# A change to a kernel

A Trainium2 kernel in raw Bass. Each change is traced through the code before it is run; then its result is given, and at the end why.

## The inputs

From the reference program:

~~~python
D_MODEL = 1024
BATCH = 1
SEQ = 256
DEPTH = 2
N_MIXERS = 3
D_PLE = 256
NORM_EPS = 1e-6
Q_BLOCK = 128
NEG_INF = -1e30
MLA_HEADS = 16
MLA_Q_RANK = 384
MLA_KV_RANK = 256
MLA_NOPE = 64
MLA_ROPE = 32
MLA_V = 64
ROPE_THETA = 10000.0
DIL_PATTERNS = ((128, 1), (512, 4), (2048, 16))
DIL_GROUPS = len(DIL_PATTERNS)
DIL_HEADS = 16
DIL_HEAD_DIM = 64
REL_BUCKETS = 32
REL_MAX_DIST = 2048
FOX_HEADS = 16
FOX_HEAD_DIM = 64
D_FF = -(-8 * D_MODEL // (3 * 256)) * 256
HEAD_DIM = 64
N_MIX_HEADS = D_MODEL // HEAD_DIM
CONV_WIDTH = D_MODEL // 4
CONV_GROUPS = CONV_WIDTH // HEAD_DIM
RET_HEADS = (N_MIX_HEADS - CONV_GROUPS) // 2
MOBA_HEADS = N_MIX_HEADS - CONV_GROUPS - RET_HEADS
RET_WIDTH = RET_HEADS * HEAD_DIM
MOBA_WIDTH = MOBA_HEADS * HEAD_DIM
IN_COLS = 4 * RET_WIDTH + 3 * MOBA_WIDTH + 3 * CONV_WIDTH
CONV_K = 3
RET_CHUNK = 128
MOBA_BLOCK = 256
MOBA_TOPK = 3
MOBA_Q_CHUNK = 16
REL_MAX_DIST_2 = 128
ROPE_BASE = 10000.0
DN_ALPHA = (2.0 * DEPTH) ** 0.25
def setup_inputs(seed=0):
    out = dict(first_inputs(seed))
    for name, value in second_inputs(seed + 1).items():
        if name != "x":
            out[name + "_2"] = value
    return out
def setup_inputs(seed=0):
    import zlib
    import numpy as np
    out = dict(_drawn_inputs(seed))
    spreads = {}
    factors = {'rel_bias_2': 4.709}
    for name, (base, spread) in spreads.items():
        noise = np.random.default_rng([zlib.crc32(name.encode()), seed]).standard_normal(out[name].shape)
        drawn = base * np.exp(spread * noise) if base else spread * noise
        out[name] = jnp.asarray(drawn.astype(out[name].dtype))
    for name, factor in factors.items():
        out[name] = (out[name] * factor).astype(out[name].dtype)
    return out
~~~

## The kernel

This version passes the check below. Parts that the changes do not touch are left out, as marked.

~~~python
from contextlib import ExitStack, contextmanager
import math
import numpy as np
import concourse.bass as bass
from concourse import mybir
F32 = mybir.dt.float32
F32R = mybir.dt.float32r
I32 = mybir.dt.int32
BF16 = mybir.dt.bfloat16
ALU = mybir.AluOpType
ACT = mybir.ActivationFunctionType
AX = mybir.AxisListType
P = 128
SEQ = 256
# ... lines 15 to 19 left out
BANK = 512
# ... lines 21 to 29 left out
MLA_GROUP = 4
MLA_STEPS = 16 // MLA_GROUP
DIL = ((128, 1), (512, 4), (2048, 16))
NG = len(DIL)
PAIRS = 8
# ... lines 35 to 45 left out
PROJ_N, FFN_OUT_N = KT // 2, FT // 2
# ... lines 47 to 49 left out
STAGES = (
# ... lines 51 to 53 left out
    ("w_dil", PAIRS, DIL_WIDTHS),
# ... lines 55 to 64 left out
C_MLA = 3
# ... lines 66 to 69 left out
C_TAIL1 = C_DIL + PAIRS * 6
# ... lines 71 to 75 left out
C_OUT = tuple(c + FT for c in C_IN)
# ... lines 77 to 120 left out
def build(nc, x, pT, positions, inv_freq, gain_fm, gain_rows, onehot, rel_table, rel_table_2, causal, decay,
# ... lines 122 to 126 left out
    with ctx:
        def sb(name, shape, dt=F32, at=ctx):
            return at.enter_context(nc.sbuf_tensor(name, shape, dt))
        def sem(name):
            return ctx.enter_context(nc.semaphore(name))
# ... lines 132 to 145 left out
        gains = sb("gains", [P, len(GAINED), KT])
        fconv = sb("fconv", [P, 2, FT, 3])
        mconv = sb("mconv", [P, 2, 2, 3])
        rcos = sb("rcos", [P, TB, HD // 2])
        rsin = sb("rsin", [P, TB, HD // 2])
        pos_i = sb("pos_i", [P, TB], I32)
        pos_f = sb("pos_f", [P, TB])
        inv_f = sb("inv_f", [P, ROPE // 2])
        cos_p = sb("cos_p", [P, TB, ROPE // 2])
        sin_p = sb("sin_p", [P, TB, ROPE // 2])
        stat = sb("stat", [P, 3 * TB])
        bn6 = sb("bn6", [P, TB, 2, 6])
        mv = sb("mv", [P, TB, 2])
        var = sb("var", [P, 2 * RH])
        rstd = sb("rstd", [P, 2 * RH])
        newton = sb("newton", [P, 2 * RH])
        nhalf = sb("nhalf", [P, 2 * RH])
        mean12 = sb("mean12", [P, 2 * RH])
        nmax = sb("nmax", [P, 2 * RH])
        rsum = sb("rsum", [P, 2 * RH])
        rinv = sb("rinv", [P, 2 * RH])
        rsum_q = sb("rsum_q", [P, 2, MLA_GROUP])
        rinv_q = sb("rinv_q", [P, 2, MLA_GROUP])
        phase = sb("phase", [P, 40])
        lanes = sb("lanes", [P, 2, LANES, SEQ])
        with ExitStack() as part:
            ht_hi = sb("ht_hi", [P, FT, SEQ], F32R, part)
            ht_lo = sb("ht_lo", [P, FT, SEQ], F32R, part)
            rb_ffn = sb("rb_ffn", [P, SEQ], F32, part)
            rest = sb("rest", [P, LANES, 2, SEQ], F32, part)
        with ExitStack() as part:
            oneh = sb("oneh", [BUCKETS + 1, NG + 1, SPAN], F32, part)
            brow = sb("brow", [32 + RH, NG + 1, SPAN], F32, part)
            ang = sb("ang", [P, 3, TB, ROPE // 2], F32, part)
            a_rows = sb("a_rows", [P, TB, MLA_A], F32, part)
            k_rot = sb("k_rot", [P, TB, ROPE], F32, part)
            rtmp = sb("rtmp", [P, 4, TB, MLA_GROUP, ROPE // 2], F32, part)
            q_rows = sb("q_rows", [P, TB, MLA_GROUP, MLA_HD], F32, part)
            k_rows = sb("k_rows", [P, TB, MLA_GROUP, MLA_HD], F32, part)
            v_rows = sb("v_rows", [P, 2, TB, MLA_GROUP, MLA_V], F32, part)
            qT = sb("qT", [MLA_HD, MLA_GROUP, SEQ], F32, part)
            kT = sb("kT", [MLA_HD, MLA_GROUP, SEQ], F32, part)
            prob0 = sb("prob0", [P, MLA_GROUP * CAUSAL_W], F32, part)
            probT0 = sb("probT0", [P, MLA_GROUP * 3, P], F32, part)
            over0 = sb("over0", [P, BANK], F32, part)
            table = sb("table", [BUCKETS + 1, heads_all], F32, part)
        with ExitStack() as part:
            dqk = sb("dqk", [P, 2, NG, 2, SEQ], F32, part)
            dv = sb("dv", [P, 2, TB, NG, 2, HD], F32, part)
            dbias = sb("dbias", [P, 2, 2, 3 * NG * P], F32, part)
# ... lines 196 to 202 stand in the diff
            sc2 = sb("sc2", [P, RH, CAUSAL_W], F32, part)
            dec = sb("dec", [P, RH, CAUSAL_W], F32, part)
            mqk = sb("mqk", [P, RH // 2, 2, SEQ], F32, part)
            mvr = sb("mvr", [P, TB, RH, HD], F32, part)
            mbias = sb("mbias", [P, RH, CAUSAL_W], F32, part)
        probT2 = mbias[:, :, :].rearrange("p h k -> p (h k)").rearrange("p (j q) -> p j q", q=P)
        first_rows = t1[:, :, :].rearrange("p b f -> p (b f)").rearrange("p (k b f) -> p k b f", b=TB, f=2 * P)
        gate, conv = lanes[:, 0], lanes[:, 1]
        d_rest = lanes[:, :, :, :].rearrange("p a l t -> p (a l t)").rearrange("p (u h t) -> p u h t", h=2, t=SEQ)
        cv = lanes[:, :, :, :].rearrange("p a l t -> p (a l t)")[:, 0:4 * SEQ].rearrange("p (b f t) -> p b f t", b=2, f=2)
        def by_head(a, k):
            return a.rearrange("p (h k) -> p h k", k=k)
        psum = ctx.enter_context(nc.psum_tensor("psum", [P, 8, BANK], F32))
        flat = psum[:, :, :].rearrange("p b n -> p (b n)")
        logits = psum[:, 2:2 + RH, 0:CAUSAL_W]
        near, far = slice(0, P), slice(P, CAUSAL_W)
        ret_stats = psum[:, 2, RW:RW + 6 * RH].rearrange("p (k n) -> p k n", n=2 * RH)
        def y_rows(y, tb):
            return flat[:, y_at(*y)[tb] * BANK:y_at(*y)[tb] * BANK + D]
        staging = (gate, conv)
        unused = [s.rearrange("p a t -> p (a t)").bitcast(BF16)[:, 0:D] for s in staging]
        def table_of(tab, turns, t, kt):
            return tab[:, turns.index(t), kt:kt + 1]
        landed = [sem(f"landed{s}") for s in range(SLOTS)]
        piece_in = [sem(f"piece{k}_in") for k in range(len(PIECES))]
        piece_hi = sem("piece_hi")
        piece_lo = sem("piece_lo")
        a0_ready = sem("a0_ready")
        hi_split = sem("hi_split")
        lo_split = sem("lo_split")
        chunk_used = sem("chunk_used")
        const_in = sem("const_in")
        p_in = sem("p_in")
        x_in = [sem(f"x{tb}_in") for tb in range(TB)]
        ident_in = sem("ident_in")
        gains_in = sem("gains_in")
        g_in = [sem("g0_in"), sem("g1_in")]
        bias_src_in = sem("bias_src_in")
        table_set = sem("table_set")
        bias_made = sem("bias_made")
        brow_out = sem("brow_out")
        rows_stored = sem("rows_stored")
        tiles_stored = sem("tiles_stored")
        dbias_in = [sem("dbias0_in"), sem("dbias1_in")]
        mbias_in = sem("mbias_in")
        dec_in = sem("dec_in")
        rows_ready = sem("rows_ready")
        rows_made = sem("rows_made")
        rows_copied = sem("rows_copied")
        rows_turned = sem("rows_turned")
        y0_ready = sem("y0_ready")
        y_half_ready = sem("y_half_ready")
        r_ready = sem("r_ready")
        r_turned = sem("r_turned")
        ra_ready = sem("ra_ready")
        turned = sem("turned")
        turned_hi = sem("turned_hi")
        xt_ready = sem("xt_ready")
        squared = sem("squared")
        h_squared = sem("h_squared")
        rest_ready = sem("rest_ready")
        gate_ready = sem("gate_ready")
        conv_ready = sem("conv_ready")
        hidden_ready = sem("hidden_ready")
        sig_ready = sem("sig_ready")
        gate0_ready = sem("gate0_ready")
        p_hi_ready = sem("p_hi_ready")
        p_ready = sem("p_ready")
        a_copied = sem("a_copied")
        ang_ready = sem("ang_ready")
        sincos = sem("sincos")
        q_copied = sem("q_copied")
        heads_copied = sem("heads_copied")
        roped = sem("roped")
        q_turned = sem("q_turned")
        k_turned = sem("k_turned")
        k_copied = sem("k_copied")
        k_roped = sem("k_roped")
        q_ready = sem("q_ready")
        k_ready = sem("k_ready")
        scored = sem("scored")
        maxed = sem("maxed")
        exped = sem("exped")
        sums_inverted = sem("sums_inverted")
        sums_spread = sem("sums_spread")
        over_ready = sem("over_ready")
        o_scaled = sem("o_scaled")
        p_turned = sem("p_turned")
        pt_ready = sem("pt_ready")
        o_summed = sem("o_summed")
        o_hi = sem("o_hi")
        ot_ready = sem("ot_ready")
        dqk_copied = sem("dqk_copied")
        d_copied = sem("d_copied")
        d_rest_ready = sem("d_rest_ready")
# ... lines 298 to 305 stand in the diff
        d_hi = sem("d_hi")
        d_ready = sem("d_ready")
        ret_copied = sem("ret_copied")
        mqk_copied = sem("mqk_copied")
        mv_copied = sem("mv_copied")
        cv_copied = sem("cv_copied")
        ret_roped = sem("ret_roped")
        ret_turned = sem("ret_turned")
        rqk_ready = sem("rqk_ready")
        ret_scored = sem("ret_scored")
        ret_decayed = sem("ret_decayed")
        ret_summed = sem("ret_summed")
        ret_gated = sem("ret_gated")
        ret_centered = sem("ret_centered")
        ret_squared = sem("ret_squared")
        m_scored = sem("m_scored")
        m_maxed = sem("m_maxed")
        m_exped = sem("m_exped")
        m_probs = sem("m_probs")
        m_turned = sem("m_turned")
        m_pt = sem("m_pt")
        m_summed = sem("m_summed")
        m_hi = sem("m_hi")
        m_ready = sem("m_ready")
        cv_begun = sem("cv_begun")
        cv_ready = sem("cv_ready")
        dve_step = sem("dve_step")
        stored = sem("stored")
        block = ctx.enter_context(nc.Block())
        @block.sync
        def _(sp):
            def load_x(tb):
                sp.dma_start(h[:, tb, :], x[tb * P:(tb + 1) * P, :]).then_inc(x_in[tb], 16)
            def stream(name, i, u, c):
                width = STAGE_WIDTHS[name][u]
                off = sum(STAGE_WIDTHS[name][:u])
                if c >= SLOTS:
                    sp.wait_ge(chunk_used, c - SLOTS + 1)
                src = weights[name][i, :, off:off + width]
                sp.dma_start(raw[:, c % SLOTS, 0:width], src).then_inc(landed[c % SLOTS], 16)
            def load_piece(k):
                c, at, n, _ = PIECES[k]
                sp.dma_start(raw[:, c, at:at + n], weights["w_mla_a"][0, :, c * W + at:c * W + at + n]).then_inc(piece_in[k], 16)
            load_x(0)
            sp.dma_start(ident[:, :], identity).then_inc(ident_in, 16)
            sp.dma_start(gains[:, :, :], gain_fm).then_inc(gains_in, 16)
            load_piece(0)
            load_piece(1)
            load_x(1)
            for k in range(2, len(PIECES)):
                load_piece(k)
# ... lines 357 to 384 left out
        def _(pool):
            for k, (c, at, n, _) in enumerate(PIECES):
# ... lines 387 to 396 left out
        def _(pe):
# ... lines 398 to 417 left out
            def rows_product(c, cols, kts, lhs, banks, first, last, t=None):
                hi, lo = chunk(c, cols)
                for tb in range(TB):
                    tok = slice(tb * P, (tb + 1) * P)
                    for j, kt in enumerate(kts):
                        arrive(t, tb, kt)
                        ins = split_x(banks[tb], lhs[0][:, kt, tok], lhs[1][:, kt, tok], hi[:, j, :], lo[:, j, :],
                                      first and j == 0, last and j == len(kts) - 1)
                ins.then_inc(chunk_used, 1)
            def begin(t, cs, cols, part):
                last = len(cs) - 1
                views = []
                for k, c in enumerate(cs):
                    if k == last:
# ... lines 432 to 434 left out
                for k, view in enumerate(views):
# ... lines 436 to 476 left out
            def paired_product(c, banks, second=lambda: None):
# ... lines 478 to 480 left out
                for half, (f, both) in enumerate(parts):
# ... lines 482 to 498 left out
            def wide_block(tb, m, hi, lo, n, lhs, at, down=False, midway=None):
                tok = slice(tb * P, (tb + 1) * P)
                dst = [psum[:, at[tb] + nb, :] for nb in range(2)]
                col = [slice(nb * BANK, (nb + 1) * BANK) for nb in range(2)]
                for j in range(2):
# ... lines 504 to 508 left out
                    for nb in range(2):
                        mm(dst[nb], a_hi, hi[:, j, col[nb]], start, False)
                    for nb in range(2):
                        mm(dst[nb], a_hi, lo[:, j, col[nb]], False, False)
                    for nb in range(2):
                        ins = mm(dst[nb], a_lo, hi[:, j, col[nb]], False, stop)
                return ins
            def half_block(tb, hi, lo, n, lhs, at, down, midway=None):
                tok = slice(tb * P, (tb + 1) * P)
                for nb in range(2):
                    if nb == 1 and midway is not None:
                        midway()
                    dst, col = psum[:, at[tb] + nb, :], slice(nb * BANK, (nb + 1) * BANK)
                    for j in range(2):
                        kt = (0 if down else 2 * (n - 1)) + j
                        a_hi, a_lo = lhs[0][:, kt, tok], lhs[1][:, kt, tok]
                        mm(dst, a_hi, hi[:, j, col], False, False)
                        mm(dst, a_hi, lo[:, j, col], False, False)
                        ins = mm(dst, a_lo, hi[:, j, col], False, j == 1)
# ... lines 528 to 530 left out
            def wide_end(c, n, lhs, at, then, late, down=False, ready=lambda k: None):
# ... lines 532 to 541 left out
                for k, view in enumerate(views):
# ... lines 543 to 552 left out
            def turn_tiles(t, tb, src, wait=False):
                for k, (b, bank, kts) in enumerate(turn_parts(t, tb)):
                    if wait:
                        pe.wait_ge(rows_ready, rows_of(t, tb, k))
                    for n, kt in enumerate(kts):
# ... lines 558 to 607 left out
            def piece(k):
                return lambda kt: pe.wait_ge(piece_lo, 1 + max(p for p, (c, _, _, first) in enumerate(PIECES) if c == k and first <= kt))
            def a_product(c, cols, kts, at, first, last):
                hi, lo = chunk(c, cols)
                arrived = piece(c)
                for tb in range(TB):
                    tok = slice(tb * P, (tb + 1) * P)
                    for j, kt in enumerate(kts):
                        arrived(j)
                        arrive(T_MLA, tb, kt)
                        ins = split_x(psum[:, at[tb], 0:cols], xt_hi[:, kt, tok], xt_lo[:, kt, tok], hi[:, j, :], lo[:, j, :],
                                      first and j == 0, last and j == len(kts) - 1)
# ... lines 620 to 679 left out
            def spread(bank, off, qb, head0):
                for hh in range(2):
                    rows = slice(64 * hh, 64 * hh + 64)
                    inverse = rinv_q[:, qb, head0 + hh:head0 + hh + 1]
                    ins = mm(psum[rows, bank, off:off + P], inverse.to_broadcast([P, HD]), ident[:, :], True, True)
                return ins
# ... lines 686 to 690 left out
            def mla_sum(step, bank_free):
                pe.wait_ge(pt_ready, step + 1)
                pe.wait_ge(sums_inverted, step + 1)
                for j in range(MLA_GROUP // 2):
                    for qb in range(2):
                        ins = spread(0, j * SEQ + qb * P, qb, 2 * j)
# ... lines 697 to 722 left out
            last = MLA_STEPS - 1
            mla_scores(last)
# ... lines 725 to 728 left out
            wo1(0, lambda: mla_probs(last))
            mla_sum(last, lambda: None)
            pe.wait_ge(ot_ready, 3)
            wo2 = wo_part(0, 2)
            wo2(0)
            pe.wait_ge(ot_ready, last + 1)
            wo3 = wo_part(0, 3)
            wo3(0).then_inc(y0_ready, 1)
            wo1(1).then_inc(chunk_used, 1)
            wo2(1).then_inc(chunk_used, 1)
            turn_block(T_FFN0, 0)
            wo3(1).then_inc(chunk_used, 1)
            ffn(0)
            ple(0, T_PLE0, T_DIL)
            def d_tiles(u, pair):
                if u == 1 and pair > 0:
                    pe.wait_ge(d_maxed, 4 * pair - 2)
                if u == 2 and pair > 0:
                    pe.wait_ge(dqk_copied, NG * pair + 1)
                elif pair > 0:
                    pe.wait_ge(dqk_copied, NG * pair)
                def second():
                    if u == 0 and pair > 1:
                        pe.wait_ge(d_ready, pair - 1)
                paired_product(C_DIL + 6 * pair + u, (D_TILE[u], D_TILE[u] + 2), second)
            def d_values(n, pair):
                if n == 0 and pair > 0:
                    pe.wait_ge(d_maxed, 4 * pair - 2)
                    pe.wait_ge(dqk_copied, NG * pair + 2)
                elif n == 0:
                    pe.wait_ge(dqk_copied, BEGUN[T_DIL])
                kts = (range(0, 3), range(3, 6), range(6, 8))[n]
                rows_product(C_DIL + 6 * pair + 3 + n, 3 * P, kts, xt, [psum[:, 3, 0:3 * P], psum[:, 4, 0:3 * P]],
                             n == 0, n == 2)
            def d_near(hh, g):
                return psum[:, D_NEAR[hh], g * P:(g + 1) * P]
            def d_far(hh, g):
                at = D_FAR[hh] * BANK + g * SEQ
                return flat[:, at:at + SEQ]
            def d_scores(pair, par):
                pe.wait_ge(dqk_copied, NG * (pair + 1))
                if pair > 0:
                    pe.wait_ge(d_pt, 2 * pair)
                qk = [dqk[64 * hh:64 * hh + 64, par] for hh in range(2)]
                for g in range(NG):
                    for hh in range(2):
                        ins = mm(d_near(hh, g), qk[hh][:, g, 0, 0:P], qk[hh][:, g, 1, 0:P], True, True)
                ins.then_inc(d_scored, 1)
                pe.wait_ge(d_copied, pair + 1)
                for g in range(NG):
                    for hh in range(2):
# ... lines 780 to 786 stand in the diff
                    pe.wait_ge(d_pt, 2 * pair + 1)
                for j in range(3 * NG):
                    ins = nc.tensor.transpose(flat[:, 5 * BANK + j * P:5 * BANK + (j + 1) * P],
                                              prob1[:, hh, j * P:(j + 1) * P], ident[:, :])
                ins.then_inc(d_turned, 1)
            def d_values_sum(pair, par):
                pe.wait_ge(d_pt, 2 * pair + 2)
                pe.wait_ge(d_copied, pair + 1)
# ... lines 795 to 803 stand in the diff
                        mm(psum[rows, 2, 0:P], dv[:, par, 0, g, hh, :], probT1[:, hh, g, :], g == 0, g == NG - 1)
                for g in range(NG):
                    for kb in range(2):
                        for hh in range(2):
                            rows = slice(64 * hh, 64 * hh + 64)
                            ins = mm(psum[rows, 2, P:SEQ], dv[:, par, kb, g, hh, :], probT1[:, hh, NG + 2 * g + kb, :],
                                     g == 0 and kb == 0, g == NG - 1 and kb == 1)
                ins.then_inc(d_summed, 1)
            def d_step(pair):
                par, nxt = pair % 2, pair + 1
                d_scores(pair, par)
                d_tiles(0, nxt)
                d_tiles(1, nxt)
                d_turn(pair, 0)
                d_tiles(2, nxt)
                d_turn(pair, 1)
                for n in range(3):
                    d_values(n, nxt)
                d_values_sum(pair, par)
            begin_tiles(T_DIL, C_DIL, lambda: turn_r(3, T_DIL))
            d_tiles(2, 0)
            for n in range(3):
                d_values(n, 0)
            for pair in range(PAIRS - 1):
                d_step(pair)
            last = PAIRS - 1
            d_scores(last, 1)
            pe.wait_ge(d_ready, 2)
            pe.wait_ge(d_maxed, 4 * last + 1)
            wide_chunk(C_WO[1], 0, PROJ_N, ot, y_at("wo", 1), second=lambda: pe.wait_ge(d_maxed, 4 * last + 2))
            d_turn(last, 0)
            pe.wait_ge(d_ready, 4)
            wo1 = wo_part(1, 1)
            wo1(0, lambda: d_turn(last, 1))
            d_values_sum(last, 1)
            pe.wait_ge(d_ready, 6)
            wo2 = wo_part(1, 2)
            wo2(0)
            pe.wait_ge(d_ready, PAIRS)
            wo3 = wo_part(1, 3)
            wo3(0).then_inc(y0_ready, 1)
            wo1(1).then_inc(chunk_used, 1)
            wo2(1).then_inc(chunk_used, 1)
            turn_block(T_FFN1, 0)
            wo3(1).then_inc(chunk_used, 1)
            ffn(1)
            ple(1, T_PLE1, T_MIX2)
            for l in (2, 3):
                n = l - 2
                c = C_MIX[l]
                t = (T_MIX2, T_MIX3)[n]
# ... lines 855 to 945 left out
        def _(act):
# ... lines 947 to 951 left out
            begun = [C_MLA]
            def ahead(c, lead=2):
                while begun[0] < min(c + lead + 1, CHUNKS):
                    hi_part(begun[0])
                    begun[0] += 1
            def turn_hi_block(t, dst, tb):
                tok = slice(tb * P, (tb + 1) * P)
                for b, at, kts in turn_parts(t, tb):
                    act.wait_ge(turned, BANKS_BEFORE[t] + b + 1)
                    for n, kt in enumerate(kts):
# ... lines 962 to 968 left out
            def squares(tb, src, col, n=D, at=0):
                return nc.scalar.activation(unused[tb][:, at:at + src.shape[-1]], src, ACT.Square, scale=n ** -0.5,
                                            accum_out=stat[:, col:col + 1])
# ... lines 972 to 1007 left out
            def ffn(l):
# ... lines 1009 to 1029 left out
                last = C_OUT[l] + FFN_OUT_N - 1
                if l < 2:
                    border((T_PLE0, T_PLE1)[l], ("out", l), last, False)
                elif l == 2:
                    border(T_MIX3, None, last, False)
# ... lines 1035 to 1138 left out
            def mla_exp(step, qb):
                act.wait_ge(maxed, 2 * step + qb + 1)
                for hh in range(MLA_GROUP):
                    part = (slice(hh * P, (hh + 1) * P) if qb == 0
                            else slice(MLA_GROUP * P + hh * SEQ, MLA_GROUP * P + (hh + 1) * SEQ))
                    m = qb * MLA_GROUP + hh
                    ins = nc.scalar.activation(prob0[:, part], prob0[:, part], ACT.Exp, bias=nmax[:, m:m + 1],
                                               accum_out=rsum_q[:, qb, hh:hh + 1])
# ... lines 1147 to 1170 left out
            for step in range(1, MLA_STEPS - 1):
                mla_heads(step + 1)
                mla_pT(step)
                mla_qT(step + 1)
                ahead(C_MLA + 3 * step + 4, 3)
                mla_out(step)
                ahead(C_MLA + 3 * step + 5, 3)
            last = MLA_STEPS - 1
            ahead(C_WO[0])
            for qb in range(2):
                mla_exp(last, qb)
            ahead(C_WO[0] + 1)
            mla_pT(last)
            ahead(C_WO[0] + 1, LEAD)
            mla_out(last)
            ahead(C_WO[0] + 2, LEAD)
            border(T_FFN0, ("wo", 0), C_WO[0] + 3, True)
            load_gain(2, 0)
            ffn(0)
            ple(0, T_DIL)
            load_gain(3, 1)
            def load_dbias(pair, slot):
                of_head = bias_tiles[0:NG * 16, :, :].rearrange("(g r) q k -> r q g k", g=NG)
                for hh in range(2):
                    src = of_head[pair * 2 + hh]
                    act.dma_start(dbias[:, slot, hh, 0:3 * P].rearrange("p (g k) -> p g k", g=NG),
                                  src[:, :, P:]).then_inc(dbias_in[slot], 16)
                    act.dma_start(dbias[:, slot, hh, 3 * P:].rearrange("p (g k) -> p g k", g=NG),
                                  src).then_inc(dbias_in[slot], 16)
            def d_chunk(u, pair):
                ahead(C_DIL + 6 * pair + u)
            def d_copy(pair):
                par = pair % 2
                act.wait_ge(chunk_used, C_DIL + 6 * pair + 6)
                for tb in range(TB):
                    ins = nc.scalar.activation(dv[:, par, tb].rearrange("p g h d -> p (g h d)"), psum[:, 3 + tb, 0:3 * P],
                                               ACT.Copy, scale=rstd[:, tb:tb + 1])
                ins.then_inc(d_copied, 1)
            def d_exp(pair, hh):
                for qb, part in enumerate((slice(0, 3 * P), slice(3 * P, 9 * P))):
                    act.wait_ge(d_maxed, 4 * pair + 2 * hh + qb + 1)
                    col = 2 * hh + qb
                    nc.scalar.activation(prob1[:, hh, part], prob1[:, hh, part], ACT.Exp, bias=nmax[:, col:col + 1],
                                         accum_out=rsum_q[:, qb, hh:hh + 1]).then_inc(d_exped, 1)
            def d_pcopy(pair, hh):
                act.wait_ge(d_turned, 2 * pair + hh + 1)
                nc.scalar.activation(probT1[:, hh].rearrange("p j q -> p (j q)"),
                                     flat[:, 5 * BANK:5 * BANK + 9 * P], ACT.Copy).then_inc(d_pt, 1)
            def d_rest_copy(u, pair):
                act.wait_ge(chunk_used, C_DIL + 6 * pair + u + 1)
# ... lines 1221 to 1227 stand in the diff
                load_dbias(nxt, nxt % 2)
                d_chunk(0, nxt)
                if pair > 0:
                    d_out(pair - 1)
                d_exp(pair, 0)
                d_chunk(1, nxt)
                d_exp(pair, 1)
                d_rest_copy(0, nxt)
                d_chunk(2, nxt)
                d_rest_copy(1, nxt)
                d_pcopy(pair, 0)
                d_chunk(3, nxt)
                d_rest_copy(2, nxt)
                d_pcopy(pair, 1)
                d_chunk(4, nxt)
                d_chunk(5, nxt)
                d_copy(nxt)
            act.wait_ge(tiles_stored, 16)
            load_dbias(0, 0)
            for u in range(6):
                d_chunk(u, 0)
                if u == 2:
                    d_rest_copy(2, 0)
            act.wait_ge(r_ready, 3)
            d_copy(0)
            for pair in range(PAIRS - 1):
                d_step(pair)
            last = PAIRS - 1
            d_exp(last, 0)
            ahead(C_WO[1])
            d_exp(last, 1)
            d_pcopy(last, 0)
            d_out(last - 1)
            ahead(C_WO[1] + 1)
            d_pcopy(last, 1)
            ahead(C_WO[1] + 1, LEAD)
            d_out(last)
            ahead(C_WO[1] + 2, LEAD)
            border(T_FFN1, ("wo", 1), C_WO[1] + 3, True)
            load_gain(4, 0)
            ffn(1)
            ple(1, T_MIX2)
            load_gain(5, 1)
            for l in (2, 3):
                n = l - 2
                c = C_MIX[l]
                act.wait_ge(rows_ready, rows_of((T_MIX2, T_MIX3)[n], TB - 1, 1))
                m_src = bias_tiles[NG * 16:, :, :].rearrange("h q k -> q h k")
                act.dma_start(mbias[:, :, near], m_src[:, :, P:2 * P]).then_inc(mbias_in, 16)
                act.dma_start(mbias[:, :, far], m_src).then_inc(mbias_in, 16)
                act.dma_start(dec[:, :, :], decay).then_inc(dec_in, 16)
                for b in range(3):
                    ahead(c + 2 * b, LEAD - 1)
                    ahead(c + 2 * b + 1, LEAD - 1)
                    act.wait_ge(chunk_used, c + 2 * b + 2)
                    split = 3 * RW - 2 * BANK
                    for tb in range(TB):
                        src = psum[:, b % 2 + 2 * tb, :]
                        if b < 2:
                            ins = nc.scalar.activation(ret[:, tb, b * BANK:(b + 1) * BANK], src, ACT.Copy)
                        else:
                            nc.scalar.activation(ret[:, tb, 2 * BANK:3 * RW], src[:, 0:split], ACT.Copy)
                            ins = nc.scalar.activation(ret[:, tb, 3 * RW:], src[:, split:], ACT.Silu)
                    ins.then_inc(ret_copied, 1)
                for b in range(3):
                    ahead(c + 6 + b, LEAD - 1)
                    act.wait_ge(chunk_used, c + 7 + b)
                    ins = nc.scalar.activation(mqk[:, b].rearrange("p a t -> p (a t)"), psum[:, 5 + b, :], ACT.Copy)
                ins.then_inc(mqk_copied, 1)
                ahead(c + 9, LEAD - 1)
                act.wait_ge(ret_turned, n + 1)
                nc.scalar.activation(rqk[:, :, :].rearrange("p f t -> p (f t)"), flat[:, 2 * BANK:2 * BANK + RH * SEQ],
                                     ACT.Copy).then_inc(rqk_ready, 1)
                ahead(c + 10, LEAD - 1)
                ahead(c + 11, LEAD - 1)
                act.wait_ge(chunk_used, c + 12)
                for tb in range(TB):
                    ins = nc.scalar.activation(mvr[:, tb, :, :].rearrange("p h d -> p (h d)"), psum[:, tb, 0:RW], ACT.Copy)
                ins.then_inc(mv_copied, 1)
                ahead(c + 12, LEAD - 1)
                act.wait_ge(m_maxed, n + 1)
                for m in range(2 * RH):
                    part = sc2[:, m % RH, near if m < RH else far]
                    ins = nc.scalar.activation(part, part, ACT.Exp, bias=nmax[:, m:m + 1], accum_out=rsum[:, m:m + 1])
                ins.then_inc(m_exped, 1)
                ahead(c + 13, LEAD - 1)
# ... lines 1314 to 1335 left out
        def _(dve):
            v = nc.vector
            steps = [0, None, 0]
            def step(ins):
                steps[0] += 1
                ins.then_inc(dve_step, 1)
                dve.wait_ge(dve_step, steps[0] if steps[1] is None else steps[0] + steps[1] * steps[2])
            @contextmanager
            def loop(n, per):
                begin = steps[0]
                with dve.Fori(0, n) as i:
                    steps[1:] = [i, per]
                    yield i
                assert steps[0] - begin == per, (steps[0] - begin, per)
                steps[0] = begin + per * n
                steps[1:] = [None, 0]
# ... lines 1352 to 1417 left out
            def turn_lo_block(t, hi, lo, tb, hi_here=False):
                tok = slice(tb * P, (tb + 1) * P)
                for b, at, kts in turn_parts(t, tb):
                    if hi_here:
                        dve.wait_ge(turned, BANKS_BEFORE[t] + b + 1)
                        for n, kt in enumerate(kts):
# ... lines 1424 to 1429 left out
                    if t in GAINED:
                        for n, kt in enumerate(kts):
# ... lines 1432 to 1440 left out
            def ffn(l):
# ... lines 1442 to 1475 left out
                with loop(full, LANES * (4 if l < 2 else 5)) as i:
# ... lines 1477 to 1582 left out
            def mla_softmax(at):
                parts = ((near4, psum[:, 0, :], mask[:, 0:P], P), (far4, flat[:, BANK:3 * BANK], mask[:, P:], SEQ))
                of = lambda tile, qb: tile[:, qb * MLA_GROUP:(qb + 1) * MLA_GROUP]
                for qb, (part, src, msk, k) in enumerate(parts):
                    dve.wait_ge(scored, 2 * at + qb + 1)
                    step(v.scalar_tensor_tensor(by_head(prob0[:, part], k), by_head(src, k), MLA_HD ** -0.5,
                                                msk.unsqueeze(1).to_broadcast([P, MLA_GROUP, k]), ALU.mult, ALU.add))
                    v.tensor_reduce(of(nmax, qb), by_head(prob0[:, part], k), AX.X, ALU.max, negate=True).then_inc(maxed, 1)
            def mla_invert(at):
                dve.wait_ge(exped, 2 * at + 2)
                v.reciprocal(rinv_q[:, :, :], rsum_q[:, :, :]).then_inc(sums_inverted, 1)
            def mla_out(at):
                dve.wait_ge(sums_spread, at + 1)
                v.tensor_copy(over0[:, :], psum[:, 0, :]).then_inc(over_ready, 1)
                dve.wait_ge(over_ready, at + 1)
                dve.wait_ge(o_summed, at + 1)
                v.tensor_tensor(psum[:, 7, :], psum[:, 7, :], over0[:, :], ALU.mult).then_inc(o_scaled, 1)
                dve.wait_ge(o_hi, at + 1)
                v.tensor_tensor(ot_lo[:, bass.ds(2 * at, 2), :].rearrange("p j t -> p (j t)"), psum[:, 7, :],
                                ot_hi[:, bass.ds(2 * at, 2), :].rearrange("p j t -> p (j t)").bitcast(F32),
                                ALU.subtract).then_inc(ot_ready, 1)
            def mla_step(at):
                mla_softmax(at)
                mla_rope(at + 1)
                mla_invert(at)
                mla_kT(at + 1)
                mla_out(at)
            mla_rope(0)
            mla_kT(0, K_FIRST_AT)
            mla_step(0)
            with loop(MLA_STEPS - 2, 3) as i:
                mla_step(i + 1)
            mla_softmax(MLA_STEPS - 1)
            mla_invert(MLA_STEPS - 1)
            mla_out(MLA_STEPS - 1)
            add_rms_y(("wo", 0), 0, 1, T_FFN0)
            rms_r()
            r_rows(rb_ffn, 1, T_FFN0)
            ffn(0)
            add_rms_y(("out", 0), 1, 1, T_PLE0)
            ple(0, T_DIL)
            rms_r()
            r_rows(rb_dil, 2, T_DIL)
            def d_qk(u, par, pair, begun=False):
                if begun:
                    dve.wait_ge(rows_turned, BEGUN_BEFORE[T_DIL] + u + 1)
                    v.tensor_tensor(dqk[:, par, u], psum[:, TURNED_AT[T_DIL][u], :].rearrange("p (a t) -> p a t", a=2),
                                    rb_dil[:, :].unsqueeze(1).to_broadcast([P, 2, SEQ]), ALU.mult).then_inc(dqk_copied, 1)
                else:
                    halves = [psum[:, D_TILE[u] + 2 * half, 0:SEQ] for half in range(2)]
                    dve.wait_ge(d_rest_ready, 2 * (NG * pair + u - BEGUN[T_DIL] + 1))
                    v.tensor_tensor(halves[0], halves[0], d_rest[:, u, 0], ALU.add)
# ... lines 1635 to 1644 stand in the diff
                v.tensor_tensor(ot_lo[:, sl, :].rearrange("p j t -> p (j t)"), psum[:, 2, 0:SEQ],
# ... lines 1646 to 1653 stand in the diff
                    parts = ((slice(0, 3 * P), flat[:, near_at:near_at + 3 * P]),
                             (slice(3 * P, 9 * P), flat[:, far_at:far_at + 6 * P]))
                    for qb, (part, src) in enumerate(parts):
                        if hh == 0:
                            dve.wait_ge(d_scored, 2 * pair + qb + 1)
                        col = 2 * hh + qb
                        out = prob1[:, hh, part]
                        step(v.scalar_tensor_tensor(out, src, HD ** -0.5, bias[:, part], ALU.mult, ALU.add))
                        v.tensor_reduce(nmax[:, col:col + 1], out, AX.X, ALU.max, negate=True).then_inc(d_maxed, 1)
# ... lines 1663 to 1684 stand in the diff
            r_rows(rb_ffn, 3, T_FFN1)
            ffn(1)
            add_rms_y(("out", 1), 1, 2, T_PLE1)
            ple(1, T_MIX2)
            for l in (2, 3):
                n = l - 2
                c = C_MIX[l]
                for part in range(2):
                    dve.wait_ge(ret_copied, 3 * n + 1 + part)
                    qk = ret[:, :, part * RW:(part + 1) * RW].rearrange("p b (h d) -> p b h d", d=HD)
                    shape = [P, TB, RH, HD // 2]
                    size = TB * RH * HD // 2
                    tmp = [t1[:, :, :].rearrange("p b f -> p (b f)")[:, k * size:(k + 1) * size]
                           .rearrange("p (b h d) -> p b h d", b=TB, h=RH) for k in range(4)]
                    ins = rotate(qk[:, :, :, 0:HD // 2], qk[:, :, :, HD // 2:],
                                 rcos[:, :, :].unsqueeze(2).to_broadcast(shape), rsin[:, :, :].unsqueeze(2).to_broadcast(shape), tmp)
                    if part == 0:
                        step(ins)
                ins.then_inc(ret_roped, 1)
                dve.wait_ge(mbias_in, 32 * (n + 1))
                dve.wait_ge(m_scored, n + 1)
                step(v.scalar_tensor_tensor(sc2[:, :, :], logits, HD ** -0.5, mbias[:, :, :], ALU.mult, ALU.add))
                v.tensor_reduce(nmax[:, 0:RH], sc2[:, :, near], AX.X, ALU.max, negate=True)
                v.tensor_reduce(nmax[:, RH:], sc2[:, :, far], AX.X, ALU.max, negate=True).then_inc(m_maxed, 1)
                dve.wait_ge(dec_in, 16 * (n + 1))
                dve.wait_ge(ret_scored, n + 1)
                v.tensor_tensor(dec[:, :, :], logits, dec[:, :, :], ALU.mult).then_inc(ret_decayed, 1)
                dve.wait_ge(m_exped, n + 1)
                step(v.reciprocal(rinv[:, :], rsum[:, :]))
                for part, k, inv in ((near, P, rinv[:, 0:RH]), (far, SEQ, rinv[:, RH:])):
                    ins = v.tensor_tensor(sc2[:, :, part], sc2[:, :, part],
                                          inv.unsqueeze(2).to_broadcast([P, RH, k]), ALU.mult)
                ins.then_inc(m_probs, 1)
                dve.wait_ge(cv_copied, n + 1)
                acc = cv[:, 0]
                prod, taken = [psum[:, b, :].rearrange("p (f t) -> p f t", f=2) for b in range(2)]
                step(v.tensor_tensor(prod, prod, cv[:, 1], ALU.mult))
                for k, op in ((2, None), (1, 1), (0, 2)):
                    for f in range(2):
                        if op is None:
                            ins = v.tensor_scalar(acc[:, f, :], prod[:, f, :], mconv[:, n, f, k:k + 1], None, ALU.mult)
                        else:
                            ins = v.scalar_tensor_tensor(acc[:, f, op:], prod[:, f, 0:SEQ - op], mconv[:, n, f, k:k + 1],
                                                         acc[:, f, op:], ALU.mult, ALU.add)
                    if op != 2:
                        step(ins)
                ins.then_inc(cv_begun, 1)
                dve.wait_ge(ret_summed, n + 1)
                o_rows = psum[:, 2:4, 0:RW]
                sq = t1[:, :, RW:2 * RW]
# ... lines 1735 to 1741 left out
                spread, w, root = [ret_stats[:, k, :] for k in range(3)]
                step(v.tensor_reduce(pairs(spread), per_head(sq), AX.X, ALU.add))
                step(v.tensor_scalar(spread, spread, 1.0 / HD, LN_EPS, ALU.mult, ALU.add))
                v.tensor_scalar(nhalf[:, :], spread, -0.5, None, ALU.mult)
                step(v.tensor_scalar(w.bitcast(I32), spread.bitcast(I32), 1, None, ALU.logical_shift_right))
# ... lines 1747 to 1817 left out
def paired(w, n, left, right, step=P):
# ... lines 1819 to 1822 left out
def pack(a):
# ... lines 1824 to 1840 left out
    for i in range(PAIRS):
# ... lines 1842 to 1888 left out
~~~

## The check

Each version is built for the chip and then run in the instruction-level simulator with its race detector on. The run must end, and the outputs must be finite and agree with the reference within bounds. A version can fail by a data race, a semaphore race, a deadlock, NaN or inf, wrong values, a read of memory that it has not written, or a refusal by the build. The simulator fills memory that was never written with NaN and refuses most reads of bytes that still belong to an earlier tile.

## Change 1, to the kernel above

~~~diff
--- before.py
+++ after.py
@@ -196,7 +196,6 @@
             prob1 = sb("prob1", [P, 2, 3 * NG * P], F32, part)
             probT1 = sb("probT1", [P, 2, 3 * NG, P], F32, part)
             rb_dil = sb("rb_dil", [P, SEQ], F32, part)
-            over1 = sb("over1", [P, SEQ], F32, part)
         with ExitStack() as part:
             ret = sb("ret", [P, TB, 4 * RW], F32, part)
             rqk = sb("rqk", [P, RH, SEQ], F32, part)
@@ -298,8 +297,7 @@
         d_scored = sem("d_scored")
         d_maxed = sem("d_maxed")
         d_exped = sem("d_exped")
-        d_inverted = sem("d_inverted")
-        d_scaled = sem("d_scaled")
+        d_probs = sem("d_probs")
         d_turned = sem("d_turned")
         d_pt = sem("d_pt")
         d_summed = sem("d_summed")
@@ -780,7 +778,7 @@
                         ins = mm(d_far(hh, g), qk[hh][:, g, 0, P:SEQ], qk[hh][:, g, 1, :], True, True)
                 ins.then_inc(d_scored, 1)
             def d_turn(pair, hh):
-                pe.wait_ge(d_exped, 4 * pair + 2 * hh + 2)
+                pe.wait_ge(d_probs, 2 * pair + hh + 1)
                 if hh == 0:
                     pe.wait_ge(d_maxed, 4 * pair + 4)
                 else:
@@ -795,9 +793,6 @@
                 if pair > 0:
                     pe.wait_ge(d_ready, pair)
                 pe.wait_ge(dqk_copied, NG * min(pair + 2, PAIRS))
-                pe.wait_ge(d_inverted, 2 * pair + 2)
-                for qb in range(2):
-                    spread(2, SEQ + qb * P, qb, 0)
                 for g in range(NG):
                     for hh in range(2):
                         rows = slice(64 * hh, 64 * hh + 64)
@@ -1221,7 +1216,7 @@
                 for half in range(2):
                     nc.scalar.activation(d_rest[:, u, half], psum[:, D_TILE[u] + 2 * half, SEQ:2 * SEQ], ACT.Copy).then_inc(d_rest_ready, 1)
             def d_out(pair):
-                act.wait_ge(d_scaled, pair + 1)
+                act.wait_ge(d_summed, pair + 1)
                 nc.scalar.activation(ot_hi[:, pair, :], psum[:, 2, 0:SEQ], ACT.Copy).then_inc(d_hi, 1)
             def d_step(pair):
                 nxt = pair + 1
@@ -1635,10 +1630,6 @@
                     step(v.tensor_tensor(halves[1], halves[1], d_rest[:, u, 1], ALU.add))
                     v.tensor_tensor(dqk[:, par, u, 0], halves[0], rb_dil[:, :], ALU.mult)
                     v.tensor_tensor(dqk[:, par, u, 1], halves[1], rb_dil[:, :], ALU.mult).then_inc(dqk_copied, 1)
-            def d_scale(pair):
-                dve.wait_ge(d_summed, pair + 1)
-                step(v.tensor_copy(over1[:, :], psum[:, 2, SEQ:2 * SEQ]))
-                v.tensor_tensor(psum[:, 2, 0:SEQ], psum[:, 2, 0:SEQ], over1[:, :], ALU.mult).then_inc(d_scaled, 1)
             def d_lo(pair):
                 dve.wait_ge(d_hi, pair + 1)
                 sl = bass.ds(pair, 1)
@@ -1646,8 +1637,6 @@
                                 ot_hi[:, sl, :].rearrange("p j t -> p (j t)").bitcast(F32), ALU.subtract).then_inc(d_ready, 1)
             def d_step(pair, par, loads, begun=True, ahead=True):
                 dve.wait_ge(dbias_in[par], 16 * 4 * loads)
-                if begun and ahead:
-                    d_scale(pair - 1)
                 for hh in range(2):
                     bias = dbias[:, par, hh, :]
                     near_at, far_at = D_NEAR[hh] * BANK, D_FAR[hh] * BANK
@@ -1663,22 +1652,23 @@
                         if col == 0 and begun and ahead:
                             d_lo(pair - 1)
                 if not ahead:
-                    d_scale(pair - 1)
                     d_lo(pair - 1)
                 for hh in range(2):
                     dve.wait_ge(d_exped, 4 * pair + 2 * hh + 2)
-                    v.reciprocal(rinv_q[:, :, hh:hh + 1], rsum_q[:, :, hh:hh + 1]).then_inc(d_inverted, 1)
+                    step(v.reciprocal(rinv_q[:, :, hh:hh + 1], rsum_q[:, :, hh:hh + 1]))
+                    for qb, part in enumerate((slice(0, 3 * P), slice(3 * P, 9 * P))):
+                        ins = v.tensor_scalar(prob1[:, hh, part], prob1[:, hh, part], rinv_q[:, qb, hh:hh + 1], None, ALU.mult)
+                    ins.then_inc(d_probs, 1)
                 if ahead:
                     for u in range(NG):
                         d_qk(u, 1 - par, pair + 1)
             for u in range(NG):
                 d_qk(u, 0, 0, u < BEGUN[T_DIL])
             d_step(0, 0, 1, False)
-            with loop(PAIRS // 2 - 1, 2 * (2 * 2 + 1 + NG)) as i:
+            with loop(PAIRS // 2 - 1, 2 * (2 * 2 + 2 + NG)) as i:
                 for u in range(2):
                     d_step(1 + u + 2 * i, 1 - u, 1 + u + i)
             d_step(PAIRS - 1, 1, PAIRS // 2, ahead=False)
-            d_scale(PAIRS - 1)
             d_lo(PAIRS - 1)
             add_rms_y(("wo", 1), 0, 2, T_FFN1)
             rms_r()
~~~

### Trace

1. The hunks in order.
   - (a) `over1` [P, SEQ] leaves SBUF.
   - (b) Semaphores `d_inverted` and `d_scaled` go, and `d_probs` comes.
   - (c) PE `d_turn` waits on `d_probs` at `2*pair+hh+1` instead of `d_exped`.
   - (d) `d_values_sum` loses the `d_inverted` wait and the two `spread` calls into bank 2, columns 256..511.
   - (e) ACT `d_out` waits on `d_summed` instead of `d_scaled`.
   - (f) DVE `d_scale` is deleted.
   - (g) Its call at the head of `d_step` is deleted.
   - (h) Its call in the `not ahead` branch is deleted; the reciprocal becomes a `step`, and two `tensor_scalar` per head scale `prob1` and raise `d_probs`.
   - (i) The loop constant becomes `2 * (2 * 2 + 2 + NG)`.
   - (j) The final `d_scale(PAIRS - 1)` is deleted.

2. Names and space. SBUF shrinks by 1 KiB per partition. In the printed lines the users of `over1`, `d_inverted` and `d_scaled` are exactly the removed ones. `d_probs` is declared, raised by DVE and waited on by PE. Nothing is left dangling here.

3. Does the loop assertion hold? The steps in one looped `d_step` are four from `step(v.scalar_tensor_tensor(...))` (2 heads x 2 query blocks), two from the new reciprocals, and one for each `d_qk` at `step(v.tensor_tensor(halves[1], ...))`, so three. The sum is 9, and two per trip give 18. The constant is 2*(4+2+3) = 18. The old body had 4+1+3 = 8, or 16, which matches its constant. The builder's count agrees.

4. Operands of the new multiply. `prob1[:, hh, part]` is fp32 in SBUF, and `rinv_q[:, qb, hh:hh+1]` is a [P,1] fp32 pointer scalar. One tensor input and one scalar are legal on VectorE. The Trainium skill's page on VectorE warns that a same-engine [P,1] statistic is read stale without a semaphore. Here the reciprocal is wrapped in `step`, which waits on `dve_step`, so the warning is met.
   - `d_exped` counts per pair are 4*pair+2 for head 0 and 4*pair+4 for head 1. DVE waits for `4*pair+2*hh+2`, so both exponentials of the head and both `rsum_q` columns are complete.

5. `d_probs` arithmetic. Pair 0 raises it to 1 and then 2. Pair 3 raises it to 7 and 8, and pair 7 to 15 and 16. The PE waits are `2*pair+hh+1`: 1 and 2, 7 and 8, 15 and 16. The near and far multiplies are consecutive on a FIFO engine and the increment rides on the later one. The counts match.

6. Can `prob1` be overwritten while PE transposes it? The next pair's first write follows `dve.wait_ge(d_scored, 2 * pair + qb + 1)`. PE issues `d_scores(pair)` after both turns of `pair-1`, and the skill states that matmuls complete in program order. That closes it.

7. Bank 2 in `d_values_sum`. Without the spreads, the group at columns 0:P starts at `g == 0` and ends. Only then does the group at P:SEQ start, with `g == 0 and kb == 0`. The heads lie on partitions 0..63 and 64..127, which are different quadrants. No open group has its written bits cleared by another's first matmul.
   - Readers: ACT `d_out` waits for `d_summed >= pair+1`, and DVE `d_lo` waits for `d_hi >= pair+1`. PE's next sum waits for `d_ready >= pair`. `d_tiles(0, nxt)` has its `second` wait for `d_ready` at `nxt-1`. The removed `d_scale` was the only DVE write of that region between the sum and `d_out`, so the shorter chain is still ordered.

8. Ordering in the first pair. DVE in `d_step(0, 0, 1, False)` runs the softmax with no `d_lo`, then waits for `d_exped` 2, scales, waits for 4, scales, and goes to `d_qk(…, 1)`. ACT runs `d_exp(0,0)`, `d_exp(0,1)`, then `d_rest_copy(0,1)`, and only later `d_pcopy(0,0)`. Neither exponential needs a turn. PE gets `d_probs` 1 at `d_turn(0,0)`. `d_tiles(2,1)` needs `dqk_copied` 4, which DVE gives after its scaling. No cycle here.

9. Middle pair 3. DVE, after column 0, calls `d_lo(2)` and waits for `d_hi >= 3`. ACT in `d_step(3)` performs `d_out(2)` before `d_exp(3,0)`, and `d_out(2)` needs `d_summed` 3, which PE raised before `d_scores(3)`. DVE proceeds, and `d_probs` reaches 7 and 8. The loop trips run through pair 6, the last of them doing `d_out(5)`, so `d_hi` is 6 and `d_probs` is 14.

10. The last pair, 7, has another order on both engines. ACT reads `d_exp(last, 0)`, `ahead(C_WO[1])`, `d_exp(last, 1)`, `d_pcopy(last, 0)`, then `d_out(last - 1)`. DVE runs `d_step(7, 1, 4, ahead=False)`: `if col == 0 and begun and ahead` is false, so the softmax finishes, and then `if not ahead: d_lo(pair - 1)` comes before the reciprocal loop. Is there a circle?
    - DVE in `d_lo(6)`: `dve.wait_ge(d_hi, pair + 1)` needs 7, and `d_hi` stands at 6.
    - The seventh `d_hi` is raised by ACT `d_out(6)`, which stands behind `d_pcopy(7, 0)` on ACT's queue.
    - `d_pcopy(7, 0)` waits for `d_turned >= 15`, and 14 turns have been made.
    - The fifteenth is PE `d_turn(7, 0)`, which now waits for `d_probs >= 15`, and `d_probs` stands at 14.
    - `d_probs` 15 is raised by DVE after `d_lo(6)`.
    
    The circle DVE, ACT, PE, DVE is complete.

11. Could another instruction break it? `d_hi` is raised only in `d_out`, `d_turned` only in `d_turn`, and `d_probs` only in the new loop, one increment each. Before the change `d_turn` waited for `d_exped` 30, which ACT raises from its own two exponentials ahead of `d_pcopy`, so DVE was not part of the chain. The old `d_scale(6)` there needed only `d_summed` 7, already raised. The stop therefore does not depend on timing.

12. Weighing. Steps 3 to 9 leave no refusal, race or wrong value in the first seven pairs. The wait circle at pair 7 is met on every schedule. The forecast is that the run stops there, with DVE held on `d_hi` 7, ACT on `d_turned` 15 and PE on `d_probs` 15.

Verdict before the run: it deadlocks (chance of passing: 3 in 100).

### Result

The version deadlocked.

~~~text
DeadlockException: Deadlock detected!
simulate(): machine quiescent with 37 timeline(s) still parked — deadlock:
  core 0 I-10865: parked on SemWait { wait: SyncWait { sync_type: semaphore, id: 193, ant_name: Some("d_turned"), wait_mode: sem_ge_imm, wait_value: Some(15), wait_reg: None }, receive_overhead_ns: 8 }
  core 0 I-12565: parked on SemWait { wait: SyncWait { sync_type: semaphore, id: 196, ant_name: Some("d_hi"), wait_mode: sem_ge_imm, wait_value: Some(7), wait_reg: None }, receive_overhead_ns: 7 }
[cut]
~~~

## Trying a fix

Step 10 found this circle. The message shows its two printed sides, `d_turned` 15 and `d_hi` 7; the list is cut before any `d_probs` line. One repair is to raise `d_probs` 15 without `d_hi` 7, by moving the last pair's `d_lo(pair - 1)` after the scaling loop.

~~~diff
--- before.py
+++ after.py
@@ -1652,6 +1652,4 @@
                         if col == 0 and begun and ahead:
                             d_lo(pair - 1)
-                if not ahead:
-                    d_lo(pair - 1)
                 for hh in range(2):
                     dve.wait_ge(d_exped, 4 * pair + 2 * hh + 2)
@@ -1663,4 +1661,6 @@
                     for u in range(NG):
                         d_qk(u, 1 - par, pair + 1)
+                else:
+                    d_lo(pair - 1)
             for u in range(NG):
                 d_qk(u, 0, 0, u < BEGUN[T_DIL])
~~~

Scaling now needs only `d_exped` 30 and 32, which ACT raises before `d_pcopy(last, 0)`. The turn, the copy, `d_out(6)` and `d_lo(6)` can then follow. PE's last sum still waits for `d_ready` 7, so bank 2 stays protected. The loop's 18 steps are untouched. The remaining risk is a later fault hidden by the stop, such as one in left-out lines; the printed orders show none. Chance of passing: 91 in 100.

The patched version passed the check.

The check passed, which confirms that the wait circle is gone and that no second fault that the check can see stood behind it; the patched version was not run on a chip. The patch cures the fault and keeps the whole change, with one call moved and no wait added. It gives up computing pair 6's low part before pair 7's scaling. Moving ACT's `d_out(last - 1)` ahead of `d_pcopy(last, 0)` is another place.

## Why change 1 failed

Each engine takes its queue in order, so a wait blocks every increment behind it, and a circle of such waits stops on every schedule. The rule comes from the code's waits. Before the change `d_turn(7, 0)` waited for `d_exped` and `d_maxed`, whose increments all stand ahead of the blocking waits. A chip would hang too: the Trainium skill's page on debugging hangs names unsatisfiable semaphore waits as a cause.

The trace in hindsight. The forecast was right. Step 10 decided it, by following the last pair's different order on ACT and DVE. Step 11 has one false phrase: "so DVE was not part of the chain". In the old code `d_turn(7, 0)` also waited for `d_maxed` 4*7+4 = 32, and each `d_exp` waited for `d_maxed` too, all raised by DVE. Those increments stand before `d_lo(6)`, so the conclusion holds. The claims in step 11 about which code raises each semaphore rest on the printed lines. The patched version keeps the new multiplies and the step count, and its pass settles the doubts of steps 3 to 8 as far as the check reaches.

To carry over. When a change makes one engine's wait depend on another engine's later work, walk the circle of waits through the separately written last iteration as well as the loop, because its instruction order can differ on each queue.
